# A change to a kernel

A Trainium2 kernel in raw Bass. Each change is traced through the code before it is run; then its result is given, and at the end why.

## The inputs

From the reference program:

~~~python
D_MODEL = 2048
BATCH = 1
SEQ = 256
DEPTH = 1
HEAD_DIM = 128
ATTN_WIDTH = 3 * D_MODEL // 4
N_ATTN_HEADS = ATTN_WIDTH // HEAD_DIM
ATTN_GROUPS = ((128, 1), (512, 4), (2048, 16))
N_GROUPS = len(ATTN_GROUPS)
HEADS_PER_GROUP = N_ATTN_HEADS // N_GROUPS
ATTN_OUT_WIDTH = HEADS_PER_GROUP * HEAD_DIM
BAND = 128
ROPE_THETA = 10000.0
POOL_WIDTH = D_MODEL // 4
POOL_WINDOWS = (2, 4, 8, 16)
POOL_GROUP = POOL_WIDTH // len(POOL_WINDOWS)
IN_WIDTH = 3 * ATTN_WIDTH + POOL_WIDTH + 2 * D_MODEL
PEER_HEADS = 8
PEER_QUERY_DIM = 256
PEER_HALF = PEER_QUERY_DIM // 2
PEER_N_KEYS = 128
PEER_N_EXPERTS = PEER_N_KEYS * PEER_N_KEYS
PEER_TOPK = 16
PEER_CHUNK = 128
EPS = 1e-6
CTX_LEN = 256
GRID_W = 64
DA_HEADS = 8
DA_HALF = HEAD_DIM // 2
MLA_HEADS = 8
MLA_NOPE = 128
MLA_ROPE = 64
MLA_V = 128
Q_RANK = 384
KV_RANK = 256
ROPE_DIM = 64
ROPE_BASE = 10000.0
D_FF = 5632
CONV_W = 3
N_MOD = 6
Q_BLOCK = 128
DA_WIDTH = DA_HEADS * HEAD_DIM
MLA_WIDTH = MLA_HEADS * MLA_V
def setup_inputs(seed=0):
    out = dict(first_inputs(seed))
    for name, value in second_inputs(seed + 1).items():
        if name != "x":
            out[name + "_2"] = value
    return out
def setup_inputs(seed=0):
    import zlib
    import numpy as np
    out = dict(_drawn_inputs(seed))
    spreads = {}
    factors = {'ada_b': 3.513,
     'norm1_g': 8.0,
     'pool_scale': 3.372,
     'norm2_g': 6.858,
     'final_g': 2.877,
     'norm1_w_2': 7.817,
     'q_norm_w_2': 8.0,
     'kv_norm_w_2': 8.0,
     'w_uq_2': 3.122,
     'lambda_q1_2': 4.538,
     'lambda_q2_2': 8.0,
     'lambda_k2_2': 8.0,
     'subln_w_2': 17.28,
     'norm2_w_2': 3.768,
     'conv_b_2': 8.0}
    for name, (base, spread) in spreads.items():
        noise = np.random.default_rng([zlib.crc32(name.encode()), seed]).standard_normal(out[name].shape)
        drawn = base * np.exp(spread * noise) if base else spread * noise
        out[name] = jnp.asarray(drawn.astype(out[name].dtype))
    for name, factor in factors.items():
        out[name] = (out[name] * factor).astype(out[name].dtype)
    return out
~~~

## The kernel

This version passes the check below. Parts that the changes do not touch are left out, as marked.

~~~python
from contextlib import ExitStack
import numpy as np
import concourse.bass as bass
from concourse import mybir
ALU = mybir.AluOpType
ACT = mybir.ActivationFunctionType
AX = mybir.AxisListType.X
F32 = mybir.dt.float32
F32R = mybir.dt.float32r
U32 = mybir.dt.uint32
BF16 = mybir.dt.bfloat16
P = 128
T = 256
D = 2048
KC = D // P
# ... lines 16 to 26 left out
EH = 8
TOPK = 16
# ... lines 29 to 34 left out
CTX = 256
TA = CTX + T
H2 = 8
SM_DA = 64 ** -0.5
SM_MLA = 192 ** -0.5
LAMBDA_INIT = 0.8 - 0.6
FF = 5632 // P
RING = 4
BANKS = 4
U = 8
PIECES = 4
APART = 64 / 1024
DEEP = 2 * PIECES
# ... lines 48 to 50 left out
ROW_SLOT = [r % 2 for r in range(14)] + [j % 4 for j in range(26)] + [(3, 0, 1)[j % 3] for j in range(12)] + \
# ... lines 52 to 59 left out
PB = 4
# ... lines 61 to 68 left out
OUTS = {}
# ... lines 70 to 73 left out
    OUTS[_name] = _t
    _t += _n
MIX_AFTER = 35
SPLIT, USED = {}, {}
# ... lines 78 to 83 left out
    SPLIT[_name], USED[_name] = _t, _n
# ... lines 85 to 103 left out
NORM_AT = {n[0]: i for i, n in enumerate(NORMS)}
ADDED = KC - 2
# ... lines 106 to 113 stand in the diff
        return sum(max(1, n[1] // 4) for n in ahead)
    if what == "scaled":
        return sum(n[1] for n in ahead)
    return sum(n[1] for n in ahead if n[4])
class Chain:
    def __init__(self, eng, sem):
        self.eng, self.sem, self.n, self.turn = eng, sem, 0, None
# ... lines 121 to 123 left out
    def sync(self):
        if self.turn is None:
            self.eng.wait_ge(self.sem, self.n)
        else:
            base, i, per = self.turn
            self.eng.wait_ge(self.sem, i * per + (base + self.n))
# ... lines 130 to 135 left out
    def leave(self, turns):
        base, _, per = self.turn
        assert self.n == per, (self.n, per)
        self.n, self.turn = base + per * turns, None
def build_program(nc, A, out):
    with ExitStack() as ctx:
        def sb(name, shape, dt=F32):
            return ctx.enter_context(nc.sbuf_tensor(name, shape, dt))
        def sem(name):
            return ctx.enter_context(nc.semaphore(name))
        hT = sb("hT", [P, KC, T])
# ... lines 147 to 149 left out
        mod1 = sb("mod1", [P, 96])
        mod2 = sb("mod2", [P, 96])
        modc = sb("modc", [P, 32])
        modt = sb("modt", [P, 16])
        coef = sb("coef", [P, KC])
        coef_f = sb("coef_f", [P, 2 * KC])[:, 0:KC]
        rs = sb("rs", [P, TA])
# ... lines 157 to 163 left out
        ring_low = nc.alloc_sbuf_tensor_at("ring_low", [P, RING, D], F32R, offset=nc.lookup_mloc("ring").addr)[:]
        def split_room(name, kb, *shape):
            return nc.alloc_sbuf_tensor_at(name, [P, *shape], F32R, offset=arena_at + int(kb * 1024))[:]
        ps = ctx.enter_context(nc.psum_tensor("ps", [P, 8, 512], F32))
        gates_dram = nc.dram_tensor("gates_scratch", (NG, P, NBLK, 16 * BLK), F32, kind="Internal").ap()
        def room(kb, *shape, dt=F32):
            n = int(np.prod(shape))
            at = int(kb * 256)
# ... lines 172 to 182 left out
        def vc(name):
            return vec[:, VEC[name][0]:VEC[name][1]]
        ada0 = [room(16 + 8 * j, D) for j in range(4)]
        X = room(0, KC, T)
        qk = room(16, 24, T)
        v1 = room(40, 2, HEADS * P)
        ga = room(52, KC, T)
# ... lines 190 to 200 left out
        sq1 = room(52, KC, T)
        XL1, XH1 = split_room("x_low_1", 52, KC, T), split_room("x_high_1", 68, KC, T)
        W1 = split_room("w_parts_1", 84 + APART, DEEP, PB * P)
        GH, GL = split_room("merged_high", 0, KC, T), split_room("merged_low", 16, KC, T)
        WO = split_room("w_parts_out", 32 + APART, DEEP, PB * P)
# ... lines 206 to 209 left out
        halves = cb[:, 1, :].bitcast(BF16).rearrange("p (a h j k) -> p a h j k", a=2, h=EH, j=TOPK)
# ... lines 211 to 218 left out
        XF = ada[:, :, :].rearrange("p a (b c) -> p (a b) c", c=T)
# ... lines 220 to 235 left out
        XL, XH = split_room("x_low", 0, KC, T), split_room("x_high", 16, KC, T)
        ATH, ATL = split_room("at_high", 32, 16, T), split_room("at_low", 48, 16, T)
        G = room(64, NBLK, 16 * BLK)
        WP = split_room("w_parts", 80 + APART, DEEP, PB * P)
        junk = ps[:, 4:8, :].rearrange("p a b -> p (a b)")
        gl = room(99.5, 2, T)
        sq_h, sq_g = room(0, KC, T), room(64, KC, T)
        ctxT = room(16, KC, T)
        sq_ctx = room(32, KC, T)
        X2 = nc.alloc_sbuf_tensor_at("x2", [P, KC, TA], F32, offset=arena_at + 81 * 1024)[:]
        X2L, X2H = split_room("x2_low", 81, KC, TA), split_room("x2_high", 49, KC, TA)
        W2 = split_room("w_parts_2", 113 + APART, DEEP, PB * P)
        q2 = room(0, H2, T)
# ... lines 249 to 296 left out
        acc_full = sem("acc_full")
# ... lines 298 to 334 left out
        merged = sem("merged")
# ... lines 336 to 338 left out
        root_ready = sem("root_ready")
        root_first = sem("root_first")
        unit_ready = sem("unit_ready")
        squares_added = sem("squares_added")
        x_ready = sem("x_ready")
        final_ready = sem("final_ready")
        score_ready = sem("score_ready")
        score_copied = sem("score_copied")
        topf_ready = sem("topf_ready")
        ids_spread = sem("ids_spread")
# ... lines 349 to 377 left out
        lo_ready = sem("lo_ready")
        piece_used = sem("piece_used")
        xh_ready = sem("xh_ready")
        xl_ready = sem("xl_ready")
# ... lines 382 to 384 left out
        def _(sp):
# ... lines 386 to 421 left out
            first = OUTS["peer"] + 1 - RING
# ... lines 423 to 426 left out
            first = OUTS["q2"] + 1 - RING
# ... lines 428 to 440 left out
            first = OUTS["up"] + 1 - RING
# ... lines 442 to 456 left out
        def _(pool_e):
# ... lines 458 to 497 left out
            pool_e.wait_ge(acc_full, OUTS["peer"] + 32 * (TURNS - 1) + 16)
            pool_e.dma_start(ctxT, A["ctx"]).then_inc(ctx_in, 16)
        @block.scalar
        def _(act):
            ch = Chain(act, act_done)
            def act_fn(*a, **k):
                return nc.scalar.activation(*a, **k)
            def norm(name, src, sqd, dst, shift=None, cols=T, high_to=None, also_high=None):
# ... lines 506 to 510 left out
                act_fn(rs[:, 0:cols], rs[:, 0:cols], ACT.Sqrt).then_inc(std_ready, 1)
                if shift is not None:
                    for k in range(n):
                        act.wait_ge(scaled, before(name, "scaled") + k + 1)
                        act_fn(dst[:, k, :] if high_to is None else high_to[:, k, :], dst[:, k, :], ACT.Identity,
                               bias=shift[:, k:k + 1]).then_inc(shifted, 1)
                if also_high is not None:
                    act.wait_ge(shifted, before(name, "shifted") + n)
                    for b in range(4):
                        act_fn(also_high[:, 4 * b:4 * b + 4, :], dst[:, 4 * b:4 * b + 4, :], ACT.Copy)\
                            .then_inc(xh_ready, 1)
            def square(dst, src, **k):
                act_fn(dst, src, ACT.Square, **k).then_inc(sq_ready, 1)
            def root(name, **k):
                act.wait_ge(mean_ready, RUN[name] + 1)
# ... lines 526 to 540 stand in the diff
                    used, full = at_free(stage_name, i, per, u, j)
                    if fresh:
                        pass
                    elif full is None:
                        act.wait_ge(piece_used, used)
                    else:
                        act.wait_ge(acc_full, full)
                    m = (pieces * u + j) % DEEP
                    act_fn(parts[:, m, 0:w], ring[:, slot, j * PB * P:j * PB * P + w], ACT.Copy)\
                        .then_inc(hi_ready, 1)
            def tile_in(name, i, per, u):
                act.wait_ge(w_slot[u % RING], i * (16 * per // RING) + 16 * ((TILES[name] + u) // RING + 1))
# ... lines 553 to 555 left out
            for b in range(4):
                act_fn(X[:, 4 * b:4 * b + 4, :], hT[:, 4 * b:4 * b + 4, :], ACT.Square).then_inc(squared, 1)
            act.wait_ge(var_ready, 1)
            act_fn(rs[:, 0:T], rs[:, 0:T], ACT.Sqrt).then_inc(std_ready, 1)
            act.wait_ge(gain_ready, 1)
            def x_chunk(k):
                act.wait_ge(a0_used, 2 * k + 2)
                ch.tick(act_fn(coef[:, k:k + 1], mod1[:, 16 + k:17 + k], ACT.Identity, scale=vc("norm1_g")[:, k:k + 1],
                               bias=coef_f[:, k:k + 1]))
# ... lines 565 to 567 left out
                act_fn(XH1[:, k, :], X[:, k, :], ACT.Copy).then_inc(x1_high, 1)
# ... lines 569 to 602 left out
            for k in range(36):
                o = OUTS["gate"] + k + (4 if k > MIX_AFTER else 0)
                act.wait_ge(acc_full, o + 1)
                if k < 4:
                    act_fn(pads[0][:, k, PAD:], ps[:, o % BANKS, 0:T], ACT.Copy).then_inc(acc_free, 1)
                else:
# ... lines 609 to 612 left out
                    to = ga[:, k - 4, :] if k < 20 else gb[:, k - 20, :]
                    act_fn(to, ps[:, o % BANKS, 0:T], ACT.Sigmoid).then_inc(acc_free, 1)
                if k == MIX_AFTER:
                    for g in range(4):
                        o = OUTS["gate"] + MIX_AFTER + 1 + g
                        act.wait_ge(acc_full, o + 1)
                        act_fn(pool[:, g, :], ps[:, o % BANKS, 0:T], ACT.Copy,
                               scale=vc("pool_scale")[:, g:g + 1]).then_inc(acc_free, 1)
                u = (k - 1) // 4
                if k % 4 == 1 and u < 8:
                    act.wait_ge(max_ready, u + 1)
                    s = sc1[:, :, 0:P * (u % 2 + 1)]
                    act_fn(s, s, ACT.Exp, bias=small[:, 0:1], accum_out=small[:, 1:2]).then_inc(exp_ready, 1)
                if k % 4 == 2 and u < 8:
# ... lines 627 to 630 left out
                    act_fn(pt1[:, 0:w], ps[:, 6:8, :].rearrange("p a b -> p (a b)")[:, 0:w], ACT.Copy)\
                        .then_inc(pt_copied, 1)
                if k % 4 == 0 and k:
                    u = k // 4 - 1
# ... lines 635 to 647 stand in the diff
                elif n < 18:
                    tile_in("wq", 0, 0, n - 16)
                    high(WP, "wq", 0, 0, n - 16, n - 16, fresh=True)
                else:
                    root_table()
                if n >= 3:
                    c = n - 3
# ... lines 655 to 661 stand in the diff
                       ps[:, 4 + h % 2, :].rearrange("p (t c k) -> p t c k", t=2, c=2), ACT.Copy)\
                    .then_inc(score_copied, 1)
            for n in range(16):
                if n + 2 < 16:
                    tile_in("wq", 0, 0, n + 2)
                    high(WP, "wq", 0, 0, n + 2, (n + 2) % RING)
                o = OUTS["wq"] + n
                act.wait_ge(acc_full, o + 1)
                act_fn(pq[:, n, :], ps[:, o % BANKS, 0:T], ACT.Copy).then_inc(acc_free, 1)
# ... lines 671 to 673 left out
            def hold(n):
                o = OUTS["ahead"] + n
                act.wait_ge(acc_full, o + 1)
                act_fn(held[:, n, :], ps[:, o % BANKS, 0:T], ACT.Gelu).then_inc(acc_free, 1)
            def spread(tb):
                act.wait_ge(topf_ready, tb + 1)
                for j in range(2):
                    act_fn(ids_wide[j], topf.rearrange("p (h s) k -> p h s k", s=2)[:, :, j, :].unsqueeze(3)
                           .broadcast_to([P, EH, TOPK, TOPK]), ACT.Copy).then_inc(ids_spread, 1)
# ... lines 683 to 724 left out
                            tile_in("first", 0, 0, u)
# ... lines 726 to 740 left out
                    tile_in("first", 0, 0, u + 1)
# ... lines 742 to 749 left out
            def gelu(i, u):
                act.wait_ge(acc_full, i * 32 + (OUTS["peer"] + u + 1))
# ... lines 752 to 772 left out
            peer_turn(TURNS - 1, last=True)
            root_table()
# ... lines 775 to 781 stand in the diff
            def out_copy(o, to, n=T):
                act.wait_ge(acc_full, o + 1)
                src = ps[:, o % BANKS, 0:n]
                if len(to.shape) == 3:
                    src = src.rearrange("p (a b) -> p a b", a=to.shape[1])
                return act_fn(to, src, ACT.Copy)
            def root_of(name, cols):
                act.wait_ge(var_ready, NORM_AT[name] + 1)
                act_fn(rs[:, 0:cols], rs[:, 0:cols], ACT.Sqrt).then_inc(std_ready, 1)
            for n in range(31):
# ... lines 792 to 812 left out
                elif name == "c2":
                    to = ckv[:, u, :] if u < 2 else kr if u == 2 else cq[:, u - 3, :]
# ... lines 815 to 826 left out
            for n in range(16):
                to = kn[:, n, :] if n < 8 else vm[:, :, (n - 8) * P:(n - 7) * P]
# ... lines 829 to 831 left out
            def stage_exp(u):
                two = u < 16
                act.wait_ge(max_ready, 8 + 1 + u + 1)
                for j in range(2 if two else 1):
                    c = 4 * (u % 3) + j
                    ins = act_fn(prob[u % 3][:, j, :], ps[:, 2 * (u % 3) + j, :], ACT.Exp,
                                 bias=small[:, c:c + 1], scale=SM_DA if two else SM_MLA,
# ... lines 839 to 855 left out
            for s in range(32 + 1):
# ... lines 857 to 862 left out
                if s in (17, 18):
                    four = slice(4 * (s - 17), 4 * (s - 17) + 4)
                    act.wait_ge(o_copied, 8 + 16)
                    act_fn(sq8[:, four, :], mix[:, four, :], ACT.Square).then_inc(sub_sq, 1)
# ... lines 867 to 869 left out
                if s in (28, 29):
                    four = slice(4 * (s - 28), 4 * (s - 28) + 4)
                    act.wait_ge(mixed, s - 27)
                    act_fn(MH[:, four, :], mix[:, four, :], ACT.Copy).then_inc(mix_high, 1)
# ... lines 874 to 876 left out
            for n in range(1, KC + 3):
# ... lines 878 to 885 left out
                if n >= 3:
                    c = n - 3
# ... lines 888 to 894 stand in the diff
                act_fn(gp[p % 2][:, 1:T + 1], ps[:, (OUTS["up"] + 2 * p) % BANKS, 0:T], ACT.Copy)\
                    .then_inc(g_row, 1)
# ... lines 897 to 933 left out
        def _(pe):
            mm = nc.tensor.matmul
# ... lines 936 to 944 left out
            def blocks(to, slot, n, moving, at=0):
# ... lines 946 to 959 left out
            def piece(to, parts, m, wait, slot, at, first, n, high, low, k_all):
                pe.wait_ge(lo_ready, wait)
                for b in range(n):
                    k = first + b
                    w_high = parts[:, m, b * P:(b + 1) * P]
                    w_low = ring_low[:, slot, (at + b) * P:(at + b + 1) * P]
                    mm(to, w_high, high(k), start=(k == 0), stop=False)
                    mm(to, w_high, low(k), start=False, stop=False)
                    ins = mm(to, w_low, high(k), start=False, stop=(k == k_all - 1))
                return ins
            def split_tile(name, i, per, u, to, parts, high, low, slot=None):
                for j in range(PIECES):
                    ins = piece(to, parts, (PIECES * u + j) % DEEP,
# ... lines 973 to 993 stand in the diff
                if last:
                    ins.then_inc(sum_ready, 1)
# ... lines 996 to 1003 stand in the diff
                    if u >= 2 and run not in SUMS_ADDED:
                        sum_squares(run, u - 2, u - 1, sq1)
                if run in SUMS_ADDED:
                    sum_added(run, sq1)
                for c in range(ADDED, KC):
                    sum_squares(run, c, c + 1, sq1, last=(c == KC - 1))
            def split_values(name, i, per, m, bank_of, parts, high, low, tbs, turn=0):
                for t in range(2):
                    u = 2 * m + t
                    for j in range(PIECES):
                        pe.wait_ge(lo_ready, i * (per * PIECES) + (16 + SPLIT[name] + PIECES * u + j + 1))
                        for tb in range(tbs):
                            to, tok = bank_of(tb), slice(tb * P, (tb + 1) * P)
                            for b in range(2):
                                k = 8 * t + 2 * j + b
                                cols = slice(b * 2 * P, (b + 1) * 2 * P)
                                w_high = parts[:, (PIECES * u + j) % DEEP, cols]
# ... lines 1021 to 1026 left out
                        ins.then_inc(piece_used if j < PIECES - 1 else acc_full, 1)
# ... lines 1028 to 1030 left out
            for k in range(KC):
                pe.wait_ge(x1_ready, k + 1)
                for j in range(PIECES):
                    pe.wait_ge(lo_ready, 16 + SPLIT["qk"] + PIECES * k + j + 1)
                    for t in range(PB):
                        u = PB * j + t
                        to, cols = ps[:, u // 2, (u % 2) * T:(u % 2 + 1) * T], slice(t * P, (t + 1) * P)
                        w_high = W1[:, (PIECES * k + j) % DEEP, cols]
# ... lines 1039 to 1091 left out
            for k in range(36):
                o = OUTS["gate"] + k + (4 if k > MIX_AFTER else 0)
                one(TILES["gate"] + k, o,
                    lambda s, b: blocks(ps[:, b, 0:T], s, KC, lambda c: X[:, c, :]).then_inc(acc_full, 1))
                if k == MIX_AFTER:
                    pe.wait_ge(pooled, 1)
                    for g in range(4):
                        o = OUTS["gate"] + MIX_AFTER + 1 + g
                        bank(o)
                        mm(ps[:, o % BANKS, 0:T], mixw[:, g, :], pads[2][:, g, PAD:], start=True, stop=True)\
                            .then_inc(acc_full, 1)
# ... lines 1103 to 1112 left out
            for t in range(8):
                src = attn if t % 2 == 0 else pool
                pe.wait_ge(w_slot[t % RING], 16 * ((TILES["branch"] + t) // RING + 1))
                for n in range(4):
# ... lines 1117 to 1125 stand in the diff
                    pe.wait_ge(score_copied, h - 1)
                for tb in range(2):
                    for j in range(2):
                        c = 2 * h + j
                        ins = mm(ps[:, 4 + h % 2, (2 * tb + j) * P:(2 * tb + j + 1) * P],
                                 pq[:, c, tb * P:(tb + 1) * P], keys[:, c, :], start=True, stop=True)
# ... lines 1132 to 1138 stand in the diff
                split_tile("wq", 0, 0, n, ps[:, o % BANKS, 0:T], WP, lambda k: XH[:, k, :], lambda k: XL[:, k, :])
                if n % 2 == 0 and n:
# ... lines 1141 to 1149 left out
            def ahead(u, ks=range(KC)):
                tile, o = TILES["ahead"] + u, OUTS["ahead"] + u
# ... lines 1152 to 1157 left out
                if ks[-1] == KC - 1:
                    ins.then_inc(acc_full, 1)
# ... lines 1160 to 1176 left out
            for u in range(16):
                bank(OUTS["first"] + u)
                for j in range(PIECES):
                    if u == 0:
                        pe.wait_ge(at_ready, PB * (j + 1) + TWO)
# ... lines 1182 to 1184 left out
                    ins.then_inc(piece_used if j < PIECES - 1 else acc_full, 1)
            def expert_tile(i, u):
                pe.wait_ge(acc_free, i * 32 + (OUTS["peer"] + u + 1))
                xh, xl = (XH, XL) if u < 16 else (ATH, ATL)
                for j in range(PIECES):
                    if u == 16:
                        pe.wait_ge(at_ready, i * 16 + (16 + PB * (j + 1) + TWO))
# ... lines 1192 to 1194 left out
                    ins.then_inc(piece_used if j < PIECES - 1 else acc_full, 1)
# ... lines 1196 to 1203 left out
            sum_added("a2", sq_h)
            sum_added("a2", sq_g, 5)
# ... lines 1206 to 1212 stand in the diff
                bank(OUTS["q2"] + u)
                split_tile("q2", 0, 0, u, ps[:, u % BANKS, 0:T], W2, x_high, x_low)
            pe.wait_ge(xl_ready, X_LOW["ctx"] + 4)
# ... lines 1216 to 1228 left out
            def turn_rope(n):
# ... lines 1230 to 1232 left out
                mm(ps[:, 4 + n % 2, 0:w], cst("perm2"), src, start=True, stop=True).then_inc(rotated, 1)
            for m in range(4):
                bank(OUTS["v2"] + 2 * m + 1)
                split_values("v2", 0, 0, m,
                             lambda tb: ps[:, (OUTS["v2"] + 2 * m + tb // 2) % BANKS, (tb % 2) * T:(tb % 2 + 1) * T],
                             W2, X2H, X2L, 4, turn=22)
# ... lines 1239 to 1304 left out
            for s in range(32 + 1):
# ... lines 1306 to 1311 left out
                if s in (19, 21):
# ... lines 1313 to 1316 left out
                    for j in range(2):
                        ins = mm(ps[:, 1 + 2 * j, :], ones, sq8[:, 4 * b + 2 * j:4 * b + 2 * j + 2, :],
                                 start=True, stop=True)
                    ins.then_inc(sub_sum, 1)
# ... lines 1321 to 1327 stand in the diff
                    for j in range(PIECES):
                        ins = piece(ps[:, (OUTS["up"] + u) % BANKS, 0:T], WF, (PIECES * u + j) % DEEP,
                                    i * (U * PIECES) + (16 + SPLIT["up"] + PIECES * u + j + 1),
                                    u % RING, PB * j, PB * j, PB, lambda k: XH[:, k, :], lambda k: XL[:, k, :], KC)
                        ins.then_inc(piece_used if j < PIECES - 1 else acc_full, 1)
# ... lines 1333 to 1336 left out
            def down_tiles(i, last=False):
                for n in range(4):
                    pe.wait_ge(acc_free, i * 4 + (OUTS["down"] + n + 1))
                    for p in range(12):
# ... lines 1341 to 1345 left out
                        ins.then_inc(piece_used if p < 11 else acc_full, 1)
# ... lines 1347 to 1354 left out
        def _(dve):
            ch = Chain(dve, dve_done)
            vv = nc.vector
            def ada_static(tile, to):
                r = tile - 32
                at = row_room[ROW_SLOT[r]]
# ... lines 1361 to 1374 left out
            def gain_of(scale, g):
                ch.link(vv.scalar_tensor_tensor(coef[:], scale, 1.0, g, ALU.add, ALU.mult))
            def mean(name):
                dve.wait_ge(sum_ready, RUN[name] + 1)
                vv.tensor_scalar(rs[:, 0:T], ps[:, 4, 0:T], 1.0 / D, EPS, ALU.mult, ALU.add).then_inc(mean_ready, 1)
            def invert(name):
                dve.wait_ge(root_ready, RUN[name] + 1)
                ch.link(vv.reciprocal(rs[:, 0:T], rs[:, 0:T]))
            def add_squares(name, c, ready, *squares):
                dve.wait_ge(sq_ready, SQUARES[name] + ready)
                for sqd in squares:
                    ins = vv.tensor_tensor(sqd[:, 0, :], sqd[:, 0, :], sqd[:, c, :], ALU.add)
                    if c == ADDED - 1:
                        ins.then_inc(squares_added, 1)
                    else:
# ... lines 1390 to 1413 stand in the diff
            dve.sem_inc(a_free, TWO)
            dve.sem_inc(at_ready, TWO)
            dve.sem_inc(g_copied, OHB)
            dve.sem_inc(g_full, OHB)
            def low(parts, ready, u, slot, n=PIECES * PB, pieces=PIECES):
                for j in range(pieces):
                    w = min(PB, n - PB * j) * P
                    m = (pieces * u + j) % DEEP
                    cols = slice(j * PB * P, j * PB * P + w)
# ... lines 1423 to 1434 stand in the diff
                    r = 2 * k + j
                    dve.wait_ge(a0_slot[r % 4], 16 * (r // 4 + 1))
                    vv.tensor_tensor_reduce(ada0[r % 4], ada0[r % 4], cb[:, 0, :], 1.0, 0.0, ALU.mult, ALU.add,
                                            mod1[:, 16 * j + k:16 * j + k + 1]).then_inc(a0_used, 1)
# ... lines 1439 to 1445 left out
            vv.tensor_scalar(rs[:, 0:T], ps[:, 4, 0:T], 1.0 / D, EPS, ALU.mult, ALU.add).then_inc(var_ready, 1)
            dve.wait_ge(std_ready, 1)
            ch.link(vv.reciprocal(rs[:, 0:T], rs[:, 0:T]))
            def scale_x(b):
                vv.tensor_tensor(X[:, 4 * b:4 * b + 4, :], hT[:, 4 * b:4 * b + 4, :],
                                 rs[:, 0:T].unsqueeze(1).broadcast_to([P, 4, T]), ALU.mult).then_inc(scaled_x, 1)
# ... lines 1452 to 1477 left out
            at = 40
# ... lines 1479 to 1493 left out
            def pool_rows():
# ... lines 1495 to 1497 left out
                for level in range(4):
                    to = pads[1 + level % 2]
# ... lines 1500 to 1511 left out
            for u in range(8):
# ... lines 1513 to 1531 left out
                for _ in range(GATE_ROWS[u] - 2):
                    ada_static(at, mod1[:, at:at + 1])
# ... lines 1534 to 1541 stand in the diff
                    vv.tensor_tensor(g[:, c, :], g[:, c, :], ps[:, o % BANKS, 0:T], ALU.mult).then_inc(acc_free, 1)
                if t % 2:
                    c = 4 * (t // 2)
# ... lines 1545 to 1552 stand in the diff
                dve.wait_ge(a_slot[slot], a_wait + 16 * (m // 2 + 1))
                if r < 8 and r % 2 == 0:
                    ch.link(vv.tensor_tensor_reduce(junk, ada[:, slot, :], cb[:, 1, :], 1.0, 0.0, ALU.mult,
                                                    ALU.add, modt[:, 12 + m:13 + m]))
                else:
                    vv.tensor_tensor_reduce(ada[:, slot, :], ada[:, slot, :], cb[:, 0, :], 1.0, 0.0,
                                            ALU.mult, ALU.add, modt[:, m:m + 1]).then_inc(a_free, 1)
            def keep_rows(a_wait, at4, at8):
                dve.wait_ge(a_free, a_wait)
                ch.tick(vv.tensor_copy(mod2[:, at4], modt[:, 0:4]))
# ... lines 1563 to 1571 stand in the diff
                                            ALU.mult, ALU.add).then_inc(acc_free, 1)
                    if n == 1:
                        dve.wait_ge(c_silu, 3)
                    row_of_next(n - 1, junk_wo, 16 * TWO_SLOTS)
# ... lines 1576 to 1582 stand in the diff
                    ins = vv.max(to_v[:, r, 0:8], rows[:, r, :])
                ch.link(ins)
# ... lines 1585 to 1606 left out
            for tb in range(2):
                half = slice(tb * KC, (tb + 1) * KC)
                vv.tensor_copy(topf, topi[:, half, :]).then_inc(topf_ready, 1)
# ... lines 1610 to 1660 left out
            def low_of_first(b):
                four = slice(4 * b, 4 * b + 4)
# ... lines 1663 to 1750 left out
            dve.wait_ge(sum_ready, RUN["a2"] + 1)
            ch.link(vv.tensor_scalar(rs[:, T:2 * T], ps[:, 4, 0:T], 1.0 / D, EPS, ALU.mult, ALU.add))
# ... lines 1753 to 1759 stand in the diff
                rope(n, 12 + n, 4 + n % 2, src, w, rope2[0][:, 0:m, :], rope2[1][:, 0:m, :],
                     both("cos2", m), both("sin2", m))
            def to_next(c):
                vv.scalar_tensor_tensor(hT[:, c, :], hT[:, c, :], vc("final_g")[:, c:c + 1], rs[:, T:2 * T],
# ... lines 1764 to 1827 left out
            def mix_low(b):
                four = slice(4 * b, 4 * b + 4)
# ... lines 1830 to 1838 left out
            for s in range(32):
# ... lines 1840 to 1849 left out
                if s in (24, 25):
                    four = slice(4 * (s - 24), 4 * (s - 24) + 4)
# ... lines 1852 to 1855 left out
                if s in (26, 27):
                    four = slice(4 * (s - 26), 4 * (s - 26) + 4)
# ... lines 1858 to 1867 left out
            for n in range(1, 17):
                low(WO2 if n < 15 else WF, SPLIT["wo2"] + PIECES * (n + 1) + 1, n + 1, (n + 1) % RING)
                c, o = n - 1, OUTS["wo2"] + n - 1
                dve.wait_ge(acc_full, o + 1)
                vv.scalar_tensor_tensor(hT[:, c, :], ps[:, o % BANKS, 0:T], mod2[:, 32 + c:33 + c], hT[:, c, :],
                                        ALU.mult, ALU.add).then_inc(acc_free, 1)
# ... lines 1874 to 1877 left out
            ch.sync()
            dve.sem_inc(conv_ready, TWO)
# ... lines 1880 to 1886 stand in the diff
                g, c = gp[p % 2], gc[p % 2]
                dve.wait_ge(g_row, i * 4 + (p + 1))
                ch.link(vv.tensor_scalar(c, g[:, 1:T + 1], cw[:, 1, f], vc("conv_b_2")[:, f], ALU.mult, ALU.add))
                ch.link(vv.scalar_tensor_tensor(c, g[:, 0:T], cw[:, 0, f], c, ALU.mult, ALU.add))
                vv.scalar_tensor_tensor(c, g[:, 2:T + 2], cw[:, 2, f], c, ALU.mult, ALU.add)\
                    .then_inc(conv_ready, 1)
            def hidden(i, p):
# ... lines 1894 to 1896 left out
                dve.wait_ge(acc_full, i * U + (o + 1))
# ... lines 1898 to 1953 left out
def constants():
# ... lines 1955 to 1979 left out
    low = p % 32 < 16
# ... lines 1981 to 2046 left out
~~~

## The check

Each version is built for the chip and then run in the instruction-level simulator with its race detector on. The run must end, and the outputs must be finite and agree with the reference within bounds. A version can fail by a data race, a semaphore race, a deadlock, NaN or inf, wrong values, a read of memory that it has not written, or a refusal by the build. The simulator fills memory that was never written with NaN and refuses most reads of bytes that still belong to an earlier tile.

## Change 1, to the kernel above

~~~diff
--- before.py
+++ after.py
@@ -106,8 +106,10 @@
 SUMS_ADDED = {"a2": 2, "b2": 3, "f2": 4}
 RUN = {"b1": 0, "a2": 1, "ctx": 2, "b2": 3, "f2": 4}
 SQUARES = {"b1": 0, "a2": KC, "ctx": 3 * KC, "b2": 3 * KC + 4, "f2": 4 * KC + 4}
-X_LOW = {"b1": 8, "a2": 12, "ctx": 16, "b2": 24}
-X_HIGH = {"b1": 8, "a2": 12, "ctx": 16, "b2": 20}
+X_LOW = {"b1": 8, "a2": 16, "ctx": 24, "b2": 32}
+X_HIGH = {"b1": 8, "a2": 16, "ctx": 24, "b2": 28}
+UNITS = {"b1": 0, "a2": 8, "ctx": 16, "b2": 20}
+X_BY_DVE = (3, 7, 11, 15)
 def before(name, what):
     ahead = NORMS[:NORM_AT[name]]
     if what == "squares":
@@ -526,15 +528,18 @@
                 act_fn(rs[:, 0:T], rs[:, 0:T], ACT.Sqrt, **k).then_inc(root_ready, 1)
             def root_table():
                 act_fn(small[:, 15:16], cst("ones")[:, 0:1], ACT.Sqrt)
-            def shift_high(name, z, x, xh, gain, shift, blocks=range(4)):
+            def shift_high(name, z, x, xh, gain, shift, blocks, n=4, skip=()):
                 at = KC * RUN[name]
                 for b in blocks:
-                    act.wait_ge(unit_ready, at // 4 + b + 1)
-                    for k in range(4 * b, 4 * b + 4):
-                        act_fn(x[:, k, :], z[:, k, :], ACT.Identity, bias=shift[:, k:k + 1],
-                               scale=gain[:, k:k + 1]).then_inc(x_ready, 1)
-                    act.wait_ge(x_ready, at + 4 * b + 4)
-                    act_fn(xh[:, 4 * b:4 * b + 4, :], x[:, 4 * b:4 * b + 4, :], ACT.Copy).then_inc(xh_ready, 1)
+                    act.wait_ge(unit_ready, UNITS[name] + b + 1)
+                    for k in range(n * b, n * b + n):
+                        if k not in skip:
+                            act_fn(x[:, k, :], z[:, k, :], ACT.Identity, bias=shift[:, k:k + 1],
+                                   scale=gain[:, k:k + 1]).then_inc(x_ready, 1)
+                    act.wait_ge(x_ready, at + n * b + n)
+                    act_fn(xh[:, n * b:n * b + n, :], x[:, n * b:n * b + n, :], ACT.Copy).then_inc(xh_ready, 1)
+            def shift_high_pairs(name, z, x, xh, gain, shift):
+                shift_high(name, z, x, xh, gain, shift, range(KC // 2), 2, X_BY_DVE)
             def high(parts, stage_name, i, per, u, slot, n=PIECES * PB, pieces=PIECES, fresh=False):
                 for j in range(pieces):
                     w = min(PB, n - PB * j) * P
@@ -635,13 +640,20 @@
                     act.wait_ge(o_ready, u + 1)
                     act_fn(attn[:, u // 2, (u % 2) * P:(u % 2 + 1) * P], ps[:, 7, 256:384], ACT.Copy)\
                         .then_inc(o_copied, 1)
+            def merged_high(b):
+                act.wait_ge(merged, b + 1)
+                act_fn(GH[:, 4 * b:4 * b + 4, :], ga[:, 4 * b:4 * b + 4, :], ACT.Copy).then_inc(xh_ready, 1)
+            merged_high(0)
+            merged_high(1)
             act.wait_ge(c2_in, 32)
             act_fn(cb[:, 0, :], cb[:, 0, :], ACT.Silu).then_inc(c_silu, 1)
             act_fn(cb[:, 1, :], cb[:, 1, :], ACT.Silu).then_inc(c_silu, 1)
-            for b in range(4):
-                act.wait_ge(merged, b + 1)
-                act_fn(GH[:, 4 * b:4 * b + 4, :], ga[:, 4 * b:4 * b + 4, :], ACT.Copy).then_inc(xh_ready, 1)
-            for n in range(KC + 3):
+            merged_high(2)
+            for n in range(2):
+                tile_in("wo", 0, 0, n)
+                high(WO, "wo", 0, 0, n, n, fresh=True)
+            merged_high(3)
+            for n in range(2, KC + 3):
                 if n < 16:
                     tile_in("wo", 0, 0, n)
                     high(WO, "wo", 0, 0, n, n % RING)
@@ -655,7 +667,7 @@
                     act.wait_ge(acc_free, BANKS + OUTS["wo"] + c + 1)
                     square(sq1[:, c, :], hT[:, c, :])
             root("b1")
-            shift_high("b1", sq1, XF, XH, coef, mod1[:, 48:64])
+            shift_high_pairs("b1", sq1, XF, XH, coef, mod1[:, 48:64])
             def score_out(h):
                 act.wait_ge(score_ready, h + 1)
                 act_fn(score.rearrange("p (t c) k -> p t c k", t=2)[:, :, 2 * h:2 * h + 2, :],
@@ -775,7 +787,7 @@
             squares_of(KC - 1)
             root("a2", scale=1.0 / D)
             act_fn(rs[:, T:2 * T], rs[:, T:2 * T], ACT.Sqrt).then_inc(root_first, 1)
-            shift_high("a2", sq_h, X2[:, :, CTX:], X2H[:, :, CTX:], coef_f, mod2[:, 0:KC])
+            shift_high_pairs("a2", sq_h, X2[:, :, CTX:], X2H[:, :, CTX:], coef_f, mod2[:, 0:KC])
             act.wait_ge(ctx_in, 16)
             for b in range(4):
                 square(sq_ctx[:, 4 * b:4 * b + 4, :], ctxT[:, 4 * b:4 * b + 4, :])
@@ -888,7 +900,7 @@
                     act.wait_ge(acc_free, BANKS + OUTS["wo2"] + c + 1)
                     square(sq1[:, c, :], hT[:, c, :])
             root("b2")
-            shift_high("b2", sq1, X, XH, coef, mod2[:, 48:64])
+            shift_high_pairs("b2", sq1, X, XH, coef, mod2[:, 48:64])
             def gate_row(i, p):
                 act.wait_ge(acc_full, i * U + (OUTS["up"] + 2 * p + 1))
                 act.wait_ge(conv_ready, i * 4 + (p + TWO - 1))
@@ -973,21 +985,30 @@
                                 i * (per * PIECES) + (16 + SPLIT[name] + PIECES * u + j + 1),
                                 u % RING if slot is None else slot, PB * j, PB * j, PB, high, low, KC)
                     ins.then_inc(piece_used if j < PIECES - 1 else acc_full, 1)
-            def split_pair(name, i, per, parts, to, high, low, x_low):
+            def split_pair(name, i, per, parts, to, high, low, x_low, halves=1):
                 for j in range(PIECES):
-                    pe.wait_ge(xl_ready, x_low + j + 1)
                     for t in range(2):
                         if j == 0:
                             bank(OUTS[name] + t)
-                        ins = piece(to[t], parts, PIECES * t + j,
-                                    i * (per * PIECES) + (16 + SPLIT[name] + PIECES * t + j + 1),
-                                    t, PB * j, PB * j, PB, high, low, KC)
-                        if j == PIECES - 1:
-                            ins.then_inc(acc_full, 1)
-                        elif t == 0:
-                            ins.then_inc(piece_used, 1)
-                        elif j == PIECES - 2:
-                            ins.then_inc(piece_used, PIECES - 1)
+                        pe.wait_ge(lo_ready, i * (per * PIECES) + (16 + SPLIT[name] + PIECES * t + j + 1))
+                    n = PB // halves
+                    for half in range(halves):
+                        pe.wait_ge(xl_ready, x_low + halves * j + half + 1)
+                        for t in range(2):
+                            for b in range(n * half, n * half + n):
+                                k = PB * j + b
+                                w_high = parts[:, PIECES * t + j, b * P:(b + 1) * P]
+                                mm(to[t], w_high, high(k), start=(k == 0), stop=False)
+                                mm(to[t], w_high, low(k), start=False, stop=False)
+                                ins = mm(to[t], ring_low[:, t, k * P:(k + 1) * P], high(k), start=False,
+                                         stop=(k == KC - 1))
+                            if half == halves - 1:
+                                if j == PIECES - 1:
+                                    ins.then_inc(acc_full, 1)
+                                elif t == 0:
+                                    ins.then_inc(piece_used, 1)
+                                elif j == PIECES - 2:
+                                    ins.then_inc(piece_used, PIECES - 1)
             def sum_squares(name, c, ready, sqd, b=4, last=False):
                 pe.wait_ge(sq_ready, SQUARES[name] + ready)
                 ins = mm(ps[:, b, 0:T], ones, sqd[:, c, :], start=(c == 0), stop=(c == KC - 1))
@@ -996,8 +1017,8 @@
             def sum_added(name, sqd, b=4):
                 pe.wait_ge(squares_added, SUMS_ADDED[name])
                 mm(ps[:, b, 0:T], ones, sqd[:, 0, :], start=True, stop=False)
-            def split_summed(name, parts, high, low, run):
-                for u in range(16):
+            def split_summed(name, parts, high, low, run, first=0):
+                for u in range(first, 16):
                     bank(OUTS[name] + u)
                     split_tile(name, 0, 0, u, ps[:, (OUTS[name] + u) % BANKS, 0:T], parts,
                                lambda k: high[:, k, :], lambda k: low[:, k, :])
@@ -1117,9 +1138,9 @@
                     o = OUTS["branch"] + 4 * t + n
                     bank(o)
                     blocks(ps[:, o % BANKS, 0:T], t, 4, lambda c: src[:, c, :], at=4 * n).then_inc(acc_full, 1)
-            pe.wait_ge(merged, 4)
-            pe.wait_ge(xl_ready, 4 + 4)
-            split_summed("wo", WO, GH, GL, "b1")
+            split_pair("wo", 0, 0, WO, [ps[:, (OUTS["wo"] + t) % BANKS, 0:T] for t in range(2)],
+                       lambda k: GH[:, k, :], lambda k: GL[:, k, :], 4)
+            split_summed("wo", WO, GH, GL, "b1", 2)
             def keys_of(h):
                 pe.wait_ge(acc_free, BANKS + OUTS["wq"] + 2 * h + 2)
                 if h >= 2:
@@ -1132,7 +1153,7 @@
                 ins.then_inc(score_ready, 1)
             pe.wait_ge(keys_in, 16)
             split_pair("wq", 0, 0, WP, [ps[:, (OUTS["wq"] + t) % BANKS, 0:T] for t in range(2)],
-                       lambda k: XH[:, k, :], lambda k: XL[:, k, :], X_LOW["b1"])
+                       lambda k: XH[:, k, :], lambda k: XL[:, k, :], X_LOW["b1"], 2)
             for n in range(2, 16):
                 o = OUTS["wq"] + n
                 bank(o)
@@ -1206,7 +1227,7 @@
             for c in range(ADDED, KC):
                 sum_both(c)
             x_high, x_low = (lambda k: X2H[:, k, CTX:]), (lambda k: X2L[:, k, CTX:])
-            split_pair("q2", 0, 0, W2, [ps[:, t, 0:T] for t in range(2)], x_high, x_low, X_LOW["a2"])
+            split_pair("q2", 0, 0, W2, [ps[:, t, 0:T] for t in range(2)], x_high, x_low, X_LOW["a2"], 2)
             for c in range(KC):
                 sum_squares("ctx", c, c // 4 + 1, sq_ctx, last=(c == KC - 1))
             for u in range(2, 8):
@@ -1321,7 +1342,7 @@
             pe.wait_ge(xl_ready, X_LOW["ctx"] + 4 + 4)
             split_summed("wo2", WO2, MH, ML, "b2")
             split_pair("up", 0, 0, WF, [ps[:, (OUTS["up"] + t) % BANKS, 0:T] for t in range(2)],
-                       lambda k: XH[:, k, :], lambda k: XL[:, k, :], X_LOW["b2"])
+                       lambda k: XH[:, k, :], lambda k: XL[:, k, :], X_LOW["b2"], 2)
             def up_tiles(i, first):
                 for u in range(first, U):
                     pe.wait_ge(acc_free, i * U + (OUTS["up"] + 2 * (u // 2) + 2))
@@ -1390,24 +1411,26 @@
                         ch.tick(ins)
                 if c < ADDED - 1:
                     ch.sync()
-            def unit(src, z, b):
-                four = slice(4 * b, 4 * b + 4)
-                vv.tensor_tensor(z[:, four, :], src[:, four, :], rs[:, 0:T].unsqueeze(1).broadcast_to([P, 4, T]),
+            def unit(src, z, b, n=4):
+                some = slice(n * b, n * b + n)
+                vv.tensor_tensor(z[:, some, :], src[:, some, :], rs[:, 0:T].unsqueeze(1).broadcast_to([P, n, T]),
                                  ALU.mult).then_inc(unit_ready, 1)
-            def x_low(name, x, xh, xl, b):
-                four = slice(4 * b, 4 * b + 4)
+            def x_low(name, x, xh, xl, b, n=4):
+                some = slice(n * b, n * b + n)
                 dve.wait_ge(xh_ready, X_HIGH[name] + b + 1)
-                vv.tensor_tensor(xl[:, four, :], x[:, four, :], xh[:, four, :].bitcast(F32), ALU.subtract)\
+                vv.tensor_tensor(xl[:, some, :], x[:, some, :], xh[:, some, :].bitcast(F32), ALU.subtract)\
                     .then_inc(xl_ready, 1)
-            def split_unit(name, src, z, x, xh, xl):
-                unit(src, z, 0)
-                unit(src, z, 1)
-                x_low(name, x, xh, xl, 0)
-                unit(src, z, 2)
-                x_low(name, x, xh, xl, 1)
-                unit(src, z, 3)
-                x_low(name, x, xh, xl, 2)
-                x_low(name, x, xh, xl, 3)
+            def split_unit(name, src, z, x, xh, xl, gain, shift):
+                for m in range(KC // 2 + 2):
+                    if m < KC // 2:
+                        unit(src, z, m, 2)
+                        k = 2 * m + 1
+                        if k in X_BY_DVE:
+                            dve.wait_ge(unit_ready, UNITS[name] + m + 1)
+                            vv.tensor_scalar(x[:, k, :], z[:, k, :], gain[:, k:k + 1], shift[:, k:k + 1], ALU.mult,
+                                             ALU.add).then_inc(x_ready, 1)
+                    if m >= 2:
+                        x_low(name, x, xh, xl, m - 2, 2)
             dve.sem_inc(acc_free, BANKS)
             dve.sem_inc(lo_ready, 16)
             dve.sem_inc(piece_used, PIECES - 1)
@@ -1423,12 +1446,6 @@
                     dve.wait_ge(hi_ready, ready + j)
                     vv.tensor_tensor(ring_low[:, slot, cols], ring[:, slot, cols], parts[:, m, 0:w].bitcast(F32),
                                      ALU.subtract).then_inc(lo_ready, 1)
-            def lows(x, xh, xl, ahead):
-                for b in range(4):
-                    c = slice(4 * b, 4 * b + 4)
-                    dve.wait_ge(xh_ready, ahead + b + 1)
-                    vv.tensor_tensor(xl[:, c, :], x[:, c, :], xh[:, c, :].bitcast(F32), ALU.subtract)\
-                        .then_inc(xl_ready, 1)
             dve.wait_ge(c_silu, 1)
             def rows(k):
                 for j in range(2):
@@ -1534,8 +1551,15 @@
                     at += 1
             dve.wait_ge(a_free, 2 + 64)
             ch.link(vv.tensor_tensor(mod1[:, 32:96], mod1[:, 32:96], vc("ada_b")[:, 32:96], ALU.add))
+            gain_of(mod1[:, 64:80], vc("norm2_g"))
+            def merged_low(b):
+                c = slice(4 * b, 4 * b + 4)
+                dve.wait_ge(xh_ready, 4 + b + 1)
+                vv.tensor_tensor(GL[:, c, :], ga[:, c, :], GH[:, c, :].bitcast(F32), ALU.subtract).then_inc(xl_ready, 1)
             for t in range(8):
                 g = ga if t % 2 == 0 else gb
+                if t >= 6:
+                    low(WO, SPLIT["wo"] + PIECES * (t - 6) + 1, t - 6, t - 6)
                 for n in range(4):
                     o, c = OUTS["branch"] + 4 * t + n, 4 * (t // 2) + n
                     dve.wait_ge(acc_full, o + 1)
@@ -1545,8 +1569,9 @@
                     dve.wait_ge(acc_free, BANKS + OUTS["branch"] + 4 * (t + 1))
                     vv.tensor_tensor(ga[:, c:c + 4, :], ga[:, c:c + 4, :], gb[:, c:c + 4, :], ALU.add)\
                         .then_inc(merged, 1)
-            gain_of(mod1[:, 64:80], vc("norm2_g"))
-            lows(ga, GH, GL, 4)
+                if t >= 2 and t % 2 == 0:
+                    merged_low(t // 2 - 1)
+            merged_low(3)
             def row_of_next(r, junk, a_wait):
                 m = r // 2 if r < 8 else r - 4
                 slot = m % 2
@@ -1563,9 +1588,8 @@
                 ch.tick(vv.tensor_copy(mod2[:, at8], modt[:, 4:12]))
                 ch.link(vv.tensor_copy(modc[:, at4], modt[:, 12:16]))
             for n in range(17):
-                for t in ((0, 1) if n == 0 else (n + 1,)):
-                    low(WO if t < 16 else WP, SPLIT["wo"] + PIECES * t + 1, t, t % RING)
                 if n:
+                    low(WO if n < 15 else WP, SPLIT["wo"] + PIECES * (n + 1) + 1, n + 1, (n + 1) % RING)
                     c, o = n - 1, OUTS["wo"] + n - 1
                     dve.wait_ge(acc_full, o + 1)
                     vv.scalar_tensor_tensor(hT[:, c, :], ps[:, o % BANKS, 0:T], mod1[:, 32 + c:33 + c], hT[:, c, :],
@@ -1576,7 +1600,7 @@
             dve.wait_ge(acc_free, BANKS + OUTS["wq"])
             mean("b1")
             invert("b1")
-            split_unit("b1", hT, sq1, XF, XH, XL)
+            split_unit("b1", hT, sq1, XF, XH, XL, coef, mod1[:, 48:64])
             keep_rows(TWO + 64 + 12, slice(0, 4), slice(32, 40))
             def best(to_v, to_i, rows, n):
                 for r in range(n):
@@ -1753,7 +1777,7 @@
             vv.scalar_tensor_tensor(rs[:, 0:T], rs[:, T:2 * T], EPS * D, ps[:, 5, 0:T], ALU.mult, ALU.add)\
                 .then_inc(mean_ready, 1)
             invert("a2")
-            split_unit("a2", hT, sq_h, X2[:, :, CTX:], X2H[:, :, CTX:], X2L[:, :, CTX:])
+            split_unit("a2", hT, sq_h, X2[:, :, CTX:], X2H[:, :, CTX:], X2L[:, :, CTX:], coef_f, mod2[:, 0:KC])
             def turn_rope(n):
                 src, w = rope_step(n)
                 m = w // T
@@ -1880,7 +1904,7 @@
             dve.wait_ge(acc_free, BANKS + OUTS["up"])
             mean("b2")
             invert("b2")
-            split_unit("b2", hT, sq1, X, XH, XL)
+            split_unit("b2", hT, sq1, X, XH, XL, coef, mod2[:, 48:64])
             cw = vc("conv_w_2").rearrange("p (j f) -> p j f", j=3)
             def conv(i, p):
                 f = bass.ds(i * 4 + p, 1)
~~~

### Trace

1. The hunks in order.
- Constants: `X_LOW`, `X_HIGH` renumbered, `UNITS` and `X_BY_DVE = (3, 7, 11, 15)` added.
- ACT `shift_high`: skips chunks, waits `unit_ready`, `x_ready`; pair form with n=2.
- ACT merge: `merged_high` split up, wo tiles 0 and 1 raised `fresh` (WO, `hi_ready`, `xh_ready`).
- ACT calls for b1, a2, b2: `shift_high_pairs`.
- PE `split_pair`: `lo_ready` waits apart from `xl_ready`, `halves`.
- PE `split_summed`: `first`; wo starts with a pair; wq, q2, up take `halves=2`.
- DVE `unit`, `x_low`, `split_unit`: two chunks each, four chunks of x made on DVE with `x_ready`.
- DVE `lows` removed, `merged_low` put in the branch loop; `gain_of` raised; two wo `low` calls raised; b1, a2 and b2 calls get gain and shift.

2. Counters. Is the numbering consistent? `xh_ready`: b1 starts at 8 and adds 8, so a2 starts at 16; a2 adds 8, ctx starts at 24; ctx adds 4, b2 starts at 28. `xl_ready`: b1 8, a2 16, ctx 24 plus 4, then wo2 4 (its PE wait is `X_LOW["ctx"] + 4 + 4`), b2 32. `unit_ready`: b1 0, a2 8, ctx 16, b2 20. All agree with the tables.

3. The merge on ACT and DVE: can it lock? DVE at t=2 issues `merged_low(0)`, which waits `xh_ready` 5, set by `merged_high(0)` after `merged` 1, which DVE gave at t=1. At t=4 `merged_low(1)` needs `merged` 2, given at t=3. At t=6 DVE first runs `low(WO, ...)` for tile 0, needing `hi_ready` from ACT. ACT passes `merged_high(2)` on `merged` 3, given at t=5. `merged_low(2)` comes after `low`, and its `xh_ready` is raised before the tiles. `merged_high(3)` needs t=7, whose DVE work needs `hi_ready` of tile 1, issued before it. The wo tiles 0 and 1 take ring slots 0 and 1, last held by branch tiles 4 and 5, which precede PE's t=6. The loads on SP are left out, but nothing printed makes a cycle.

4. Overlays. GH is 0 to 16 KB over X, GL 16 to 32 over qk, WO about 32 to 48 over qk and v1. `merged` 1 follows `acc_full` of branch tiles, after PE's gate matmuls on X; attention outputs were copied by ACT just before. sq1 shares 52 to 68 with ga; ACT squares chunk c only after DVE's `acc_free` for wo, issued after `merged_low(3)`, while `acc_full` also follows `xl_ready` 8. That overlay closes.

5. `gain_of` raised. It writes `coef`, last read by first-norm work on ACT long before the gates. It reads `mod1[:, 64:80]` after a `ch.link` add. Nothing later in the branch loop writes `coef`.

6. `split_pair` for wo. The `piece_used` order: t=0 adds 1 for j=0, 1, 2, then t=1 adds 3 at j=2. Totals are 3 and then 6, as two tiles in sequence would give, and the late batch of three covers t=1's pieces 0 to 2. The last pieces go by `acc_full`. `split_summed` from u=2 keeps `sum_squares(run, u - 2, ...)` from chunk 0. `xl_ready` with base 4 gives 5 to 8; with halves 2 and base 8 it gives 9 to 16, and chunk k = 4j + b with half 1 holds chunks 4j+2, 4j+3, pair 2j+1. These agree.

7. New operands. The DVE `tensor_scalar` reads SBUF z with two [P,1] fp32 scalars, `coef` and `mod1`, of one dtype, and writes SBUF x. That is legal. Its own z read is guarded by `dve.wait_ge(unit_ready, UNITS[name] + m + 1)`. The Trainium skill's Vector engine page says a same-engine read after write needs such a wait, and it is there.

8. `x_ready` now has two incrementing engines. Do the increments that meet ACT's wait stay determined? For b1, `at` = 0. ACT at b=0: `act.wait_ge(unit_ready, 1)`, activations for k=0 and k=1, each `.then_inc(x_ready, 1)`, then `act.wait_ge(x_ready, 2)`, then Copy of x[0:2] into xh. DVE issues unit 0 (m=0, k=1 is not its own), unit 1 (m=1), waits `unit_ready` 2, and does `tensor_scalar` for k=3 with `.then_inc(x_ready, 1)`.

9. Is anything holding k=3 behind ACT's k=1? DVE's first wait on `xh_ready` is `x_low(..., m - 2, 2)` at m=2, after k=3 was issued. The only other wait is on DVE's own `unit_ready`. So nothing orders DVE's k=3 increment against ACT's k=0 and k=1. The value 2 can be k=0 plus k=1, or k=0 plus k=3 while k=1 is still in flight. The Copy then reads `x[:, 1, :]`, whose sole guard is this wait. ACT issue order alone does not make the write visible; the skill page measured stale same-engine reads on ScalarE also.

10. A middle trip: b=1 waits `x_ready` 4. ACT adds k=2; k=3 is DVE's. DVE at m=2 issues unit 2, then `x_low(0)` on `xh_ready` 9, which proves only k=0, 1. At m=3 it issues unit 3 and k=7, before `x_low(1)`. So 0, 1, 3, 7 can also make 4 without k=2. At b=2 (wait 6), k=7 can stand in for k=5: a count of six does not identify 0 to 5.
The last trip, b=7, waits 16, the full total, and is sound. The same code serves a2 (`at` 16) and b2 (`at` 64), so the fault repeats.

11. Do timings hide it? By the skill's formulas, from unit 0's end ACT needs roughly 0.9 to 1 µs for two 256-wide activations with pointer operands; DVE needs a 512-element fp32 product of about 0.7 µs plus a copy-class op of some 0.3 µs. The two are close. The lack of order is structural, so a detector sees it on any timing.

12. Other waits: `x_low` on DVE reads chunk 3 of x written by DVE, behind `xh_ready` of pair 1, meant to follow `x_ready` 4. It adds no separate cause.

13. Weighing. Counts, overlays and slot cycles close. The `x_ready` wait at the first b1 pair can be met by increments of either engine in different combinations, and the read of chunk 1 depends on it. The first failure forecast is a semaphore race on `x_ready`; a data race on x chunk 1 is the same fault in another form and ranks second.

Verdict before the run: it fails with a semaphore race (chance of passing: 8 in 100).

### Result

The version failed with a semaphore race.

~~~text
SemaphoreRace: Activation (I-2068) waits for semaphore $156 x_ready >= 2, which can be met by Activation (I-2065) (incremented it to 1), Activation (I-2066) (incremented it to 2) and also by Activation (I-2065) (incremented it to 1), DVE (I-30501) (incremented it to 3): on hardware the wait may pass after either.
~~~

## Trying a fix

Step 9 found it. `x_ready >= 2` is ACT's wait at the first b1 pair; I-2065 and I-2066 are its activations for k=0 and k=1, and DVE's I-30501, likely k=3, can replace I-2066. Each engine's completions need their own count.

~~~diff
--- before.py
+++ after.py
@@ -111,4 +111,5 @@
 UNITS = {"b1": 0, "a2": 8, "ctx": 16, "b2": 20}
 X_BY_DVE = (3, 7, 11, 15)
+X_FROM_DVE = {"b1": 0, "a2": 4, "b2": 8}
 def before(name, what):
     ahead = NORMS[:NORM_AT[name]]
@@ -344,4 +345,5 @@
         squares_added = sem("squares_added")
         x_ready = sem("x_ready")
+        x_from_dve = sem("x_from_dve")
         final_ready = sem("final_ready")
         score_ready = sem("score_ready")
@@ -534,5 +536,8 @@
                     act.wait_ge(unit_ready, UNITS[name] + b + 1)
                     for k in range(n * b, n * b + n):
-                        if k not in skip:
+                        if k in skip:
+                            act.wait_ge(x_from_dve, X_FROM_DVE[name] + skip.index(k) + 1)
+                            act.sem_inc(x_ready, 1)
+                        else:
                             act_fn(x[:, k, :], z[:, k, :], ACT.Identity, bias=shift[:, k:k + 1],
                                    scale=gain[:, k:k + 1]).then_inc(x_ready, 1)
@@ -1429,5 +1434,5 @@
                             dve.wait_ge(unit_ready, UNITS[name] + m + 1)
                             vv.tensor_scalar(x[:, k, :], z[:, k, :], gain[:, k:k + 1], shift[:, k:k + 1], ALU.mult,
-                                             ALU.add).then_inc(x_ready, 1)
+                                             ALU.add).then_inc(x_from_dve, 1)
                     if m >= 2:
                         x_low(name, x, xh, xl, m - 2, 2)
~~~

DVE counts its chunks on `x_from_dve`, 4 per norm. ACT waits for the chunk, then raises `x_ready` itself, so each `x_ready` wait needs exactly the increments issued before it, and totals stay 16 per norm for any left-out waiter. No cycle appears: DVE issues k=3 before its first `xh_ready` wait, and later chunks need only older pairs. Risks are one more semaphore, `act.sem_inc` ordering, and a hidden fault in the raised merge. Chance of passing: 78 in 100.

The patched version passed the check.

The pass confirms that the `x_ready` count raised by both engines was the fault, and no second one showed; the version was not run on a chip. The patch cures it: ACT raises `x_ready` for a skipped chunk only after that chunk's own count. No overlap goes, since every skipped chunk ends its pair and the Copy needs it anyway; ACT gains a wait and an increment. That each engine's completions need their own count is stricter than the rule: the last wait of each norm takes the full total and was sound with both engines raising `x_ready`. The a2 and b2 counts were not tested alone. That keeping totals serves left-out waiters is a guess.

## Why change 1 failed

Where every increment is 1, as on `x_ready`, a wait for a count is safe only if no increment outside the ones it means to cover can help to meet it: each such increment must be ordered after the wait, or after the increments that the wait counts. DVE's increment for k=3 is ordered after neither. Before the change, in the printed lines, ACT alone incremented `x_ready`, and each wait asked for everything ACT had issued so far.

On a chip the Copy could start with chunk 1 unfinished. The ScalarE queue gives no safety: the skill page measured stale same-engine reads. XH could be taken from old bytes (not run).

The trace in hindsight. The forecast was right, decided by steps 8 and 9. Step 10 is false in "b2 (`at` 64)": `KC * RUN["b2"]` is 16 × 3 = 48. Step 11 is false in "roughly 0.9 to 1 µs" for two activations with pointer bias and scale: 186 + 213 + 186 = 585 ns each, less 93 ns overlap, gives about 1.08 µs. The result settles that the detector objects although the DVE increment came third. The data race ranked second is the same fault, and the patched version shows none. Step 3 left the loads on SP open, in left-out lines; the patched version keeps that part, so there is no deadlock there in the simulator.

To carry over. When part of a loop moves to a second engine but keeps incrementing the same semaphore, check each intermediate wait: can the second engine's later increment stand in for one the wait means to cover?
